# A change to a kernel

A Trainium2 kernel in Tile for eight cores. Each change is traced through the code before it is run; then its result is given, and at the end why.

## The inputs

From the reference program:

~~~python
D_MODEL = 1024
BATCH = 1
SEQ = 256
DEPTH = 1
CTX_LEN = 256
GRID_W = 64
N_MOD = 6
EPS = 1e-6
A_HEADS = 8
A_HEAD_DIM = 128
A_WIDTH = A_HEADS * A_HEAD_DIM
A_CHUNK = 64
B_GROUPS = 8
B_GROUP_DIM = 128
B_WIDTH = B_GROUPS * B_GROUP_DIM
B_CHUNK = 128
B_ROWS_PER_CHUNK = B_CHUNK // GRID_W
N_EXPERTS = 32
TOP_K = 4
D_EXPERT = 1024
SWIGLU_LIMIT = 7.0
SWIGLU_ALPHA = 1.702
MOE_BLOCK = 256
SPLITS = (A_WIDTH, A_WIDTH, A_WIDTH, A_WIDTH, A_WIDTH, B_WIDTH, B_WIDTH, D_MODEL, D_MODEL)
IN_WIDTH = 5 * A_WIDTH + 2 * B_WIDTH + 2 * D_MODEL
kernel_name = "hybrid_hgrn2_chunkmlp_moe_dit_block"
_drawn_inputs = setup_float32
def setup_float32(seed: int = 0) -> dict:
    key = jax.random.key(0)
    ks = jax.random.split(key, 24)
    nrm = lambda k, shape, s: s * jax.random.normal(k, shape, jnp.float32)
    L, E, F = DEPTH, N_EXPERTS, D_EXPERT
    return {
        'x': nrm(ks[0], (BATCH, SEQ, D_MODEL), 1.0),
        'c': nrm(ks[1], (BATCH, D_MODEL), 1.0),
        'ctx': nrm(ks[2], (BATCH, CTX_LEN, D_MODEL), 1.0),
        'c_ctx': nrm(ks[3], (D_MODEL,), 1.0),
        'norm1_g': 1.0 + nrm(ks[4], (L, D_MODEL), 0.02),
        'norm2_g': 1.0 + nrm(ks[5], (L, D_MODEL), 0.02),
        'w_mod': nrm(ks[6], (L, D_MODEL, N_MOD * D_MODEL), 0.5 * D_MODEL ** -0.5),
        'b_mod': nrm(ks[7], (L, N_MOD * D_MODEL), 0.02),
        'w_in': nrm(ks[8], (L, D_MODEL, IN_WIDTH), D_MODEL ** -0.5),
        'lb_fwd': nrm(ks[9], (L + 1, A_WIDTH), 0.1),
        'lb_bwd': nrm(ks[10], (L + 1, A_WIDTH), 0.1),
        'gnorm_g': 1.0 + nrm(ks[11], (L, A_HEAD_DIM), 0.02),
        'w_s': nrm(ks[12], (L, B_GROUPS, B_CHUNK, B_CHUNK), B_CHUNK ** -0.5),
        'b_s': nrm(ks[13], (L, B_GROUPS, B_CHUNK), 0.02),
        'w_branch_a': nrm(ks[14], (L, A_WIDTH, D_MODEL), A_WIDTH ** -0.5),
        'w_branch_b': nrm(ks[15], (L, B_WIDTH, D_MODEL), B_WIDTH ** -0.5),
        'w_out': nrm(ks[16], (L, D_MODEL, D_MODEL), D_MODEL ** -0.5),
        'w_router': nrm(ks[17], (L, D_MODEL, E), D_MODEL ** -0.5),
        'b_router': nrm(ks[18], (L, E), 0.01),
        'w1': nrm(ks[19], (L, E, D_MODEL, 2 * F), D_MODEL ** -0.5),
        'b1': nrm(ks[20], (L, E, 2 * F), 0.02),
        'w2': nrm(ks[21], (L, E, F, D_MODEL), F ** -0.5),
        'b2': nrm(ks[22], (L, E, D_MODEL), 0.02),
        'final_g': 1.0 + nrm(ks[23], (D_MODEL,), 0.02),
    }
def setup_float32(seed=0):
    import zlib
    import numpy as np
    out = dict(_drawn_inputs(seed))
    spreads = {}
    factors = {'ctx': 8.0,
     'c_ctx': 8.0,
     'norm1_g': 7.722,
     'norm2_g': 15.235,
     'lb_fwd': 8.0,
     'lb_bwd': 8.0,
     'gnorm_g': 8.0,
     'b_s': 8.0,
     'b_router': 38.012,
     'b1': 30.936,
     'b2': 64.0,
     'final_g': 8.121}
    for name, (base, spread) in spreads.items():
        noise = np.random.default_rng([zlib.crc32(name.encode()), seed]).standard_normal(out[name].shape)
        drawn = base * np.exp(spread * noise) if base else spread * noise
        out[name] = __import__('jax').numpy.asarray(drawn.astype(out[name].dtype))
    for name, factor in factors.items():
        out[name] = (out[name] * factor).astype(out[name].dtype)
    return out
def setup_inputs():
    return {k: jnp.asarray(v).astype(jnp.bfloat16) for k, v in setup_float32(0).items()}
~~~

## The kernel

This version passes the check below. Parts that the changes do not touch are left out, as marked.

~~~python
from concourse import mybir
import concourse.bass as bass
from concourse.kernels.custom_comms.mesh import (
    tile_mesh_einops_device,
)
BF = mybir.dt.bfloat16
F32 = mybir.dt.float32
I32 = mybir.dt.int32
U32 = mybir.dt.uint32
A = mybir.ActivationFunctionType
OP = mybir.AluOpType
AX = mybir.AxisListType
GROUPS = [list(range(8))]
C8 = ("core_a", "core_b", "hbm")
EPS = 1e-6
CAP = 64
DED = 12
NB = (6, 2, 3)
def input_shard_spec():
    return {
        "w_mod": (None, None, C8),
        "b_mod": (None, C8),
        "lb_fwd": (None, C8),
        "lb_bwd": (None, C8),
        "w_s": (None, C8, None, None),
        "b_s": (None, C8, None),
        "w_branch_a": (None, None, C8),
        "w_branch_b": (None, None, C8),
        "w_out": (None, None, C8),
        "w_router": (None, C8, None),
        "w1": (None, C8, None, None),
        "b1": (None, C8, None),
        "w2": (None, C8, None, None),
        "b2": (None, C8, None),
    }
def kernel(tc, ins, outs):
    nc = tc.nc
    V, S, T, G, SY = nc.vector, nc.scalar, nc.tensor, nc.gpsimd, nc.sync
    out = outs[0]
    SYNC = mybir.DependencyInfo(mybir.DependencyClass.Sync, mybir.DependencyReason.DATA)
    def gather(dst, src, pat, stream=None):
        tile_mesh_einops_device(tc, dst, src, repeat=pat, replica_groups=GROUPS, stream=stream)
    def rsq(dst, src, eps):
        G.tensor_scalar(dst, src, eps, None, OP.add)
        G.tensor_tensor(dst, dst, negh[:, 0:dst.shape[1]], OP.pow)
    pid_v = nc.vector.partition_id()
    pid_sp = nc.sync.partition_id()
    with tc.sbuf_pool(name="const", bufs=1) as cp, tc.sbuf_pool(name="wt", bufs=DED) as wp, tc.sbuf_pool(name="early", bufs=1) as pe:
        xg = cp.tile([128, 8, 194], F32, name="xg")
        with tc.sbuf_pool(name="ph1", bufs=1) as p1, tc.psum_pool(name="ps1", bufs=7) as pp1:
            def bank(dt=F32, shape=(128, 512), name="bk"):
                return pp1.tile(list(shape), dt, name=name, tag="bk")
            xt = pe.tile([128, 4, 1024], BF, name="xt", tag="E2")
            SY.dma_start(out=xt[:, 0:2], in_=ins["x"][0].rearrange("(t p) d -> p t d", p=128))
            rows = p1.tile([16, 128], BF, name="rows")
# ... lines 56 to 58 left out
            wm = pe.tile([128, 8, 768], BF, name="wm", tag="E1")
# ... lines 60 to 62 left out
            bm = p1.tile([6, 128], BF, name="bm")
            rowb = p1.tile([21, 128], BF, name="rowb")
# ... lines 65 to 67 left out
            wr = p1.tile([128, 32], BF, name="wr")
            SY.dma_start(out=wr[:], in_=ins["w_router"][0])
            wi = pe.tile([128, 9, 8, 128], BF, name="wi", tag="E4")
            winv = ins["w_in"][0].rearrange("(k p) (s h c) -> p k s h c", p=128, s=9, h=8)
            ORDER = [6, 5, 2, 3, 0, 1, 4, 7, 8]
# ... lines 73 to 76 left out
            ws = p1.tile([128, 128], BF, name="ws")
            late += [SY.dma_start(out=ws[:], in_=ins["w_s"][0, 0])]
            bsr = p1.tile([1, 128], BF, name="bsr")
            late += [SY.dma_start(out=bsr[:], in_=ins["b_s"][0])]
            wbb = p1.tile([128, 8, 128], BF, name="wbb")
            late += [SY.dma_start(out=wbb[:], in_=ins["w_branch_b"][0].rearrange("(k p) c -> p k c", p=128))]
            wba = p1.tile([128, 8, 128], BF, name="wba")
            late += [SY.dma_start(out=wba[:], in_=ins["w_branch_a"][0].rearrange("(k p) c -> p k c", p=128))]
            xs = p1.tile([128, 2, 128], BF, name="xs")
            late += [SY.dma_start(out=xs[:], in_=ins["x"][0].rearrange("(t p) (h c) -> p t h c", p=128, h=8)[:, :, bass.ds(pid_sp, 1), :].rearrange("p t o c -> p t (o c)"))]
            wo = p1.tile([128, 8, 128], BF, name="wo")
            late += [SY.dma_start(out=wo[:], in_=ins["w_out"][0].rearrange("(k p) c -> p k c", p=128))]
            brt = cp.tile([128, 32], BF, name="brt")
            late += [SY.dma_start(out=brt[:], in_=ins["b_router"][:, :].broadcast_to([128, 32]))]
            b1t = cp.tile([4, 2048], BF, name="b1t")
            late += [SY.dma_start(out=b1t[:], in_=ins["b1"][0])]
            b2t = cp.tile([4, 1024], BF, name="b2t")
            late += [SY.dma_start(out=b2t[:], in_=ins["b2"][0])]
            fgr = cp.tile([128, 256], BF, name="fgr")
            late += [SY.dma_start(out=fgr[:], in_=ins["final_g"].rearrange("(q n) -> q n", q=4).unsqueeze(0).broadcast_to([32, 4, 256]))]
            pieces = {}
            def after(dma, *prods):
                for p in prods:
                    tc.add_manual_dep(dma.ins, p.ins.name, SYNC, reason="exchange first")
            def load(n, tile=None, prods=()):
                e, j = n // 12, n % 12
                if tile is None:
                    tile = wp.tile([128, 2048], BF, name="wt", tag="wt")[:]
                if j < 8:
                    i = SY.dma_start(out=tile, in_=ins["w1"][0, e].rearrange("(k p) f -> p k f", p=128)[:, j])
                else:
                    m = j - 8
                    i = SY.dma_start(out=tile.rearrange("p (a f) -> p a f", a=2), in_=ins["w2"][0, e].rearrange("(k p) f -> p k f", p=128)[:, 2 * m:2 * m + 2])
                after(i, *prods)
                pieces[e, j] = tile
            nxt = 0
            idb = cp.tile([128, 128], BF, name="idb")
            G.memset(idb[:], 1.0)
            G.affine_select(out=idb[:], in_=idb[:], pattern=[[-1, 128]], compare_op=OP.is_equal, fill=0.0, base=0, channel_multiplier=1)
            idf = p1.tile([128, 128], F32, name="idf")
            G.memset(idf[:], 1.0)
            G.affine_select(out=idf[:], in_=idf[:], pattern=[[-1, 128]], compare_op=OP.is_equal, fill=0.0, base=0, channel_multiplier=1)
            onesb = cp.tile([128, 128], BF, name="onesb")
            G.memset(onesb[:], 1.0)
            onesm = cp.tile([128, 128], BF, name="onesm")
            G.memset(onesm[:], 1.0 / 128)
            negh = cp.tile([128, 2], F32, name="negh")
            G.memset(negh[:], -0.5)
            epst = cp.tile([128, 1], F32, name="epst")
            G.memset(epst[:], EPS)
            onesf = cp.tile([128, 128], F32, name="onesf")
            G.memset(onesf[:], 1.0)
            sel6 = p1.tile([6, 6, 2, 2], BF, name="sel6")
            G.memset(sel6[:], 0.0)
            G.memset(sel6[:, :, 0], 1.0)
            G.affine_select(out=sel6[:], in_=sel6[:], pattern=[[-1, 6], [0, 4]], compare_op=OP.is_equal, fill=0.0, base=0, channel_multiplier=1)
            mF = p1.tile([128, 64], I32, name="mF")
            mB = p1.tile([128, 64], I32, name="mB")
            G.memset(mF[:], 1)
            G.memset(mB[:], 1)
            for b in range(2):
                G.affine_select(out=mF[64 * b:64 * b + 64], in_=mF[64 * b:64 * b + 64], pattern=[[1, 64]], compare_op=OP.is_ge, fill=0.0, base=0, channel_multiplier=-1)
                G.affine_select(out=mB[64 * b:64 * b + 64], in_=mB[64 * b:64 * b + 64], pattern=[[-1, 64]], compare_op=OP.is_ge, fill=0.0, base=0, channel_multiplier=1)
            with tc.manual_schedule(engines={mybir.EngineType.Activation, mybir.EngineType.PE, mybir.EngineType.DVE}):
                S.preload_act_table_set("sigmoid_and_others")
                S.dma_start(out=bm[:], in_=ins["b_mod"][0].rearrange("(k p) -> k p", p=128))
                S.dma_start(out=rowb[0:8, :], in_=ins["norm1_g"][0].rearrange("(k p) -> k p", p=128))
                S.dma_start(out=rowb[8:16, :], in_=ins["norm2_g"][0].rearrange("(k p) -> k p", p=128))
                pr = bank(BF, (128, 16), "pr")
                T.transpose(pr[:], rows[:], idb[0:16, 0:16])
                ssq = p1.tile([128, 4], F32, name="ssq")
                rs1 = p1.tile([128, 4], F32, name="rs1")
                junk = p1.tile([128, 1024], BF, name="junk", tag="T4")
                xn = pe.tile([128, 4, 1024], F32, name="xn", tag="E3")
                def norm(h):
                    for t in (2 * h, 2 * h + 1):
                        S.activation(junk[:], xt[:, t], A.Square, scale=1.0 / 32, accum_out=ssq[:, t:t + 1])
                    rsq(rs1[:, 2 * h:2 * h + 2], ssq[:, 2 * h:2 * h + 2], EPS)
                    for t in (2 * h, 2 * h + 1):
                        V.tensor_scalar(xn[:, t], xt[:, t], rs1[:, t:t + 1], None, OP.mult)
                ccol = p1.tile([128, 16], F32, name="ccol")
                csg = p1.tile([128, 16], F32, name="csg")
                sc = p1.tile([128, 2, 2, 8], BF, name="sc")
# ... lines 160 to 166 left out
                pt = {}
                def turn(k, ts):
                    if k not in pt:
                        pt[k] = bank(F32, (128, 512), "pt")
                    for t in ts:
                        T.transpose(pt[k][:, 128 * t:128 * t + 128], xn[:, t, 128 * k:128 * k + 128], idf[:])
                for k in range(5):
                    turn(k, (0, 1))
# ... lines 175 to 179 left out
                msg1 = p1.tile([128, 12], F32, name="msg1")
# ... lines 181 to 183 left out
                modg = cp.tile([128, 8, 12], F32, name="modg")
# ... lines 185 to 189 left out
                cols = cp.tile([128, 21], F32, name="cols")
                V.tensor_copy(cols[:], prb[:])
                dl = p1.tile([128, 2], F32, name="dl")
                V.tensor_tensor(dl[:], cols[:, 16:20:2], cols[:, 17:20:2], OP.subtract)
                lb = p1.tile([128, 2], F32, name="lb")
                olb = p1.tile([128, 2], F32, name="olb")
                nolb = p1.tile([128, 2], F32, name="nolb")
# ... lines 197 to 200 left out
                A1 = p1.tile([128, 2, 8], F32, name="A1")
                for c in range(2):
                    V.scalar_tensor_tensor(A1[:, c], mod[:, 8:16, c], 1.0, cols[:, 0:8], OP.add, OP.mult)
                A2 = cp.tile([128, 8], F32, name="A2")
                own = p1.tile([128, 3], F32, name="own")
                hT = pe.tile([128, 8, 512], BF, name="hT", tag="E2")
                def zA(s, n, ps=None):
                    ps = bank(F32, (128, n), "z")[:] if ps is None else ps
                    for k in range(8):
                        T.matmul(ps, wi[:, s, k], hT[:, k, 0:n], start=(k == 0), stop=(k == 7), skip_group_check=True)
                    return ps
# ... lines 212 to 222 left out
                er = p1.tile([128, 256], F32, name="er", tag="Ta")
                S.activation(er[:], pv[:].rearrange("p t c -> p (t c)"), A.Erf, scale=0.7071067811865476)
                eu = p1.tile([128, 256], F32, name="eu", tag="Tc")
                S.activation(eu[:], pu_[:], A.Erf, scale=0.7071067811865476)
                vg = p1.tile([128, 2, 128], F32, name="vg")
                V.scalar_tensor_tensor(vg[:].rearrange("p t c -> p (t c)"), er[:], 1.0, pv[:].rearrange("p t c -> p (t c)"), OP.add, OP.mult)
                msg2 = p1.tile([128, 12], F32, name="msg2")
                for t in range(2):
                    m2 = V.bn_stats(msg2[:, 6 * t:6 * t + 6], vg[:, t])
                for i in late:
                    after(i, m2)
                for _ in range(NB[0]):
                    load(nxt, None, (m2,))
                    nxt += 1
                stg = p1.tile([128, 8, 12], F32, name="stg")
                gather(stg[:], msg2[:], "R p f -> S p R f", stream="s")
                triu = cp.tile([128, 128], BF, name="triu")
                G.memset(triu[:], 1.0)
                G.affine_select(out=triu[:], in_=triu[:], pattern=[[1, 128]], compare_op=OP.is_ge, fill=0.0, base=0, channel_multiplier=-1)
                sel4 = cp.tile([4, 4, CAP], BF, name="sel4")
                G.memset(sel4[:], 1.0)
                G.affine_select(out=sel4[:], in_=sel4[:], pattern=[[-1, 4], [0, CAP]], compare_op=OP.is_equal, fill=0.0, base=0, channel_multiplier=1)
                iot = cp.tile([128, CAP], F32, name="iot")
                G.iota(out=iot[:], pattern=[[1, CAP]], base=1, channel_multiplier=0, allow_small_or_imprecise_dtypes=True)
                ioe = cp.tile([128, 32], F32, name="ioe")
                G.iota(out=ioe[:], pattern=[[1, 32]], base=0, channel_multiplier=0, allow_small_or_imprecise_dtypes=True)
                bq = cp.tile([128, 128], F32, name="bq")
                G.memset(bq[:], 1.0)
                G.affine_select(out=bq[:], in_=bq[:], pattern=[[-4, 32], [0, 4]], compare_op=OP.is_ge, fill=0.0, base=0, channel_multiplier=1)
                G.affine_select(out=bq[:], in_=bq[:], pattern=[[4, 32], [0, 4]], compare_op=OP.is_ge, fill=0.0, base=3, channel_multiplier=-1)
                SC = p1.tile([128, 2, 256], BF, name="SC")
                G.memset(SC[:], 0.0)
                kh = p1.tile([128, 2, 256], BF, name="kh")
                G.memset(kh[:], 0.0)
                Xc = p1.tile([128, 2, 2, 257], F32, name="Xc")
                G.memset(Xc[:, :, :, 0:1], 0.0)
                ug = p1.tile([128, 256], F32, name="ug")
                V.scalar_tensor_tensor(ug[:], eu[:], 1.0, pu_[:], OP.add, OP.mult)
                V.scalar_tensor_tensor(A2[:], mod[:, 32:40, 0], 1.0, cols[:, 8:16], OP.add, OP.mult)
                V.tensor_copy(own[:, 0:1], mod[:, bass.ds(pid_v + 16, 1), 0])
                V.tensor_copy(own[:, 1:2], A2[:, bass.ds(pid_v, 1)])
                V.tensor_copy(own[:, 2:3], mod[:, bass.ds(pid_v + 24, 1), 0])
                wrs = p1.tile([128, 32], F32, name="wrs")
                V.tensor_scalar(wrs[:], wr[:], own[:, 1:2], None, OP.mult)
                wrf = p1.tile([128, 32], F32, name="wrf")
                V.tensor_copy(wrf[:], wr[:])
                s2b = p1.tile([128, 128], F32, name="s2b")
                V.tensor_scalar(s2b[:], onesf[:], own[:, 2:3], None, OP.mult)
                sg = p1.tile([128, 2, 512], F32, name="sg", tag="T4")
                kl = p1.tile([128, 2, 2, 512], F32, name="kl", tag="KL")
# ... lines 273 to 279 left out
                def sigm(name, ps):
                    u = p1.tile([128, 256], F32, name=name)
                    V.tensor_scalar(u[:], ps, -43.0, None, OP.max)
                    S.activation(u[:], u[:], A.Exp, scale=-1.0)
                    S.activation(u[:], u[:], A.Ln, bias=onesf[:, 0:1])
                    S.activation(u[:], u[:], A.Exp, scale=-1.0)
                    return u
                pzq = zA(0, 256)
                qq = sigm("qq", pzq)
                de = p1.tile([128, 4, 2, 256], F32, name="de", tag="DE")
# ... lines 290 to 294 left out
                g3 = p1.tile([128, 3, 2, 4], F32, name="g3")
                def scan(d, c):
                    V.tensor_tensor_scan(Xc[:, d, c, 1:257], onesf[:, 0:1].broadcast_to([128, 256]), lf[:, d, 256 * c:256 * c + 256], 0.0, OP.mult, OP.add)
                for d in range(2):
# ... lines 299 to 309 left out
                qs = p1.tile([128, 2, 256], BF, name="qs")
                ks = p1.tile([128, 2, 256], BF, name="ks")
                qb = p1.tile([128, 2, 256], BF, name="qb")
                ke = p1.tile([128, 2, 256], BF, name="ke")
                kd = p1.tile([128, 2, 256], BF, name="kd")
# ... lines 315 to 323 left out
                vt = p1.tile([128, 4, 128], BF, name="vt")
                S.copy(vt[:], pvt[:])
                pzo = zA(4, 256)
                pzg = pp1.tile([128, 2, 256], F32, name="pzg", tag="gate", bufs=1)
                for i in range(2):
                    for k in range(8):
                        T.matmul(pzg[:, i], wi[:, 7 + i, k], hT[:, k, 0:256], start=(i == 0 and k == 0), stop=(k == 7), skip_group_check=True)
                for d in range(2):
                    scan(d, 1)
                S.activation(Ec[:, 0], Xc[:, 0, 1, 1:257], A.Exp, scale=-1.0, bias=Xc[:, 0, 1, 256:257])
                S.activation(Ec[:, 1], Xc[:, 1, 1, 0:256], A.Exp)
                kT = p1.tile([128, 8, 128], BF, name="kT")
                def turnk(h, src):
                    pk = bank(BF, (128, 4, 128), "pk")
                    for d in range(2):
                        for t in range(2):
                            T.transpose(pk[:, 2 * d + t], src[:, d, 128 * t:128 * t + 128], idb[:])
                    V.tensor_copy(kT[:, h:h + 4], pk[:])
                turnk(0, ke)
                V.tensor_tensor(Ep, Ep, qq[:].unsqueeze(1).broadcast_to([128, 2, 256]), OP.mult)
                S.copy(qs[:], Ep)
                V.tensor_tensor(kd[:], Ec, kk[:, :, 256:512], OP.mult)
                so = sigm("so", pzo)
                V.scalar_tensor_tensor(so[:], so[:], cols[:, 20:21], pzo, OP.mult, OP.mult)
                pu = [bank(F32, (128, 4, 128), "pu%d" % b) for b in range(2)]
                for n in range(3):
                    for d in range(2):
                        c = n if d == 0 else 3 - n
                        r = slice(64 * (c % 2), 64 * (c % 2) + 64)
                        T.matmul(pu[c % 2][:, 2 * d + c // 2], kT[r, 2 * d + c // 2], vt[r, c // 2], start=True, stop=True)
                turnk(4, kd)
                ps0 = bank(F32, (128, 2, 128), "ps0")
                for d in range(2):
                    for t in range(2):
                        T.matmul(ps0[:, d], kT[:, 4 + 2 * d + t], vt[:, 2 + t], start=(t == 0 and d == 0), stop=(t == 1), skip_group_check=True)
                pw = bank(BF, (128, 128), "pw")
                T.transpose(pw[:], ws[:], idb[:])
                wsT = p1.tile([128, 128], BF, name="wsT")
                V.tensor_copy(wsT[:], pw[:])
                mv = p1.tile([128, 2, 2], F32, name="mv")
                rv = p1.tile([128, 2], F32, name="rv")
                vn = p1.tile([128, 2, 128], BF, name="vn")
                for t in range(2):
                    V.bn_aggr(mv[:, t], stg[:, :, 6 * t:6 * t + 6])
                rsq(rv[:], mv[:, :, 1], 4 * EPS)
                for d in range(2):
                    hv = slice(32 * d, 32 * d + 32)
                    V.tensor_copy(kh[:, d].rearrange("p (c t) -> p c t", t=64)[:, :, hv], En[:, d].rearrange("p (c t) -> p c t", t=64)[:, :, hv])
                St = p1.tile([128, 4, 2, 128], F32, name="St", tag="T4")
                Sp = p1.tile([128, 4, 2, 128], BF, name="Sp")
                V.tensor_copy(St[:, 0], ps0[:])
                S.copy(Sp[:, 0], ps0[:])
                for n in range(1, 4):
                    for d in range(2):
                        c = n - 1 if d == 0 else 4 - n
                        V.scalar_tensor_tensor(St[:, n, d], St[:, n - 1, d], g3[:, 2, d, c:c + 1], pu[c % 2][:, 2 * d + c // 2], OP.mult, OP.add)
                    S.copy(Sp[:, n], St[:, n])
                V.tensor_tensor(qb[:].rearrange(by, t=64), Ep.rearrange(by, t=64), gq, OP.mult)
                for d in range(2):
                    psc = bank(F32, (128, 4, 64), "psc")
                    for c in range(4):
                        for h in range(2):
                            src = kh if h == d else ks
                            T.matmul(psc[:, c, 32 * h:32 * h + 32], src[:, d, 128 * (c // 2):128 * (c // 2) + 128], qs[:, d, 64 * c + 32 * h:64 * c + 32 * h + 32], start=True, stop=True)
                    msk = mF if d == 0 else mB
                    scv = SC[:, d].rearrange("p (c t) -> p c t", t=64)
                    for b in range(2):
                        r = slice(64 * b, 64 * b + 64)
                        V.copy_predicated(scv[r, b:4:2], msk[r].unsqueeze(1).broadcast_to([64, 2, 64]), psc[r, b:4:2])
                psb = bank(F32, (128, 288), "psb")
                T.matmul(psb[:, 256:288], s2b[:], wrf[:], start=True, stop=True, skip_group_check=True)
                for t in range(2):
                    V.tensor_scalar(vn[:, t], vg[:, t], mv[:, t, 0:1], rv[:, t:t + 1], OP.subtract, OP.mult)
                    tt = slice(128 * t, 128 * t + 128)
                    T.matmul(psb[:, tt], vn[:, t], wsT[:], start=False, stop=False, skip_group_check=True)
                    T.matmul(psb[:, tt], onesb[0:1, :], bsr[:], start=False, stop=True, skip_group_check=True)
                msgb = p1.tile([128, 160], F32, name="msgb")
                V.scalar_tensor_tensor(msgb[:, 0:128].bitcast(BF), ug[:], 0.5, psb[:, 0:256], OP.mult, OP.mult)
                V.tensor_copy(msgb[:, 128:160], psb[:, 256:288])
                ygb = p1.tile([128, 8, 160], F32, name="ygb")
                gather(ygb[:], msgb[:], "R p f -> S p R f", stream="b")
                po = bank(F32, (128, 256), "po")
                for n in range(4):
# ... lines 407 to 414 left out
                osq = p1.tile([128, 256], BF, name="osq")
# ... lines 416 to 418 left out
                ro = p1.tile([128, 256], F32, name="ro")
# ... lines 420 to 422 left out
                msg3 = p1.tile([128, 256], BF, name="msg3")
                m3 = V.tensor_tensor(msg3[:], so[:], ro[:], OP.mult)
                yga = p1.tile([128, 8, 256], BF, name="yga")
# ... lines 426 to 430 left out
                gs = p1.tile([128, 2, 256], F32, name="gs")
# ... lines 432 to 436 left out
                xT = p1.tile([128, 256], F32, name="xT", tag="Ta")
# ... lines 438 to 447 left out
                msg4 = p1.tile([128, 256], BF, name="msg4")
                m4 = V.tensor_tensor(msg4[:], gs[:, 0], gs[:, 1], OP.add)
                mg = p1.tile([128, 8, 256], BF, name="mg")
# ... lines 451 to 454 left out
                pidf = cp.tile([128, 1], F32, name="pidf")
                V.tensor_scalar(pidf[:], ioe[:, bass.ds(pid_v, 1)], 16.0, None, OP.mult)
                iop = cp.tile([128, 16], F32, name="iop")
                G.iota(out=iop[:], pattern=[[-1, 16]], base=0, channel_multiplier=1, allow_small_or_imprecise_dtypes=True)
                mk8 = cp.tile([128, 8, 128], BF, name="mk8")
                G.memset(mk8[:], 0.0)
                for j in range(8):
                    V.tensor_scalar(mk8[:, j, j:128:8], iop[:], pidf[:], None, OP.is_equal)
                cb = cp.tile([128, 32], F32, name="cb")
                V.tensor_reduce(cb[:], ygb[:, :, 128:160].rearrange("p r n -> p n r"), AX.X, OP.add)
                V.tensor_tensor(cb[:], cb[:], brt[:], OP.add)
                pmx = bank(F32, (128, 256), "pmx")
                for r in range(8):
                    T.matmul(pmx[:], wo[:, r], mg[:, r], start=(r == 0), stop=(r == 7))
                xN = p1.tile([128, 2, 128], F32, name="xN", tag="Tb")
                xNb = p1.tile([128, 2, 128], BF, name="xNb")
                xq = p1.tile([128, 2, 128], BF, name="xq")
                msg5 = p1.tile([128, 194], F32, name="msg5")
# ... lines 473 to 485 left out
                g2l = cp.tile([128, 256], F32, name="g2l")
                pg = bank(F32, (128, 2, 128), "pg")
                dg = p1.tile([128, 2, 32, 4], F32, name="dg")
# ... lines 489 to 495 left out
            for tag, cnt in (("E1", 3), ("E3", 4), ("E4", 4), ("E2", 2)):
                big = pe.tile([128, cnt, 2048], BF, name="w" + tag, tag=tag)
# ... lines 498 to 500 left out
        with tc.sbuf_pool(name="ph2", bufs=1) as p2, tc.psum_pool(name="ps2", bufs=1) as pp2:
            acc = [[pp2.tile([128, 512], F32, name="acc%d%d" % (t, h)) for h in range(2)] for t in range(2)]
            def bank2(dt=F32, shape=(128, 512), name="b2"):
                return pp2.tile(list(shape), dt, name=name, tag="b2", bufs=4)
            xgb = xg[:].rearrange("p r f -> p (r f)").bitcast(BF).rearrange("p (r f) -> p r f", r=8)
            st = p2.tile([128, 66], F32, name="st")
            V.tensor_reduce(st[:], xg[:, :, 128:194].rearrange("p r n -> p n r"), AX.X, OP.add)
            rs2 = p2.tile([128, 2], F32, name="rs2")
            S.activation(rs2[:], st[:, 32:66:33], A.Ln, bias=epst[:])
            S.activation(rs2[:], rs2[:], A.Exp, scale=-0.5)
            lg = p2.tile([128, 2, 32], F32, name="lg")
            m8 = p2.tile([128, 2, 8], F32, name="m8")
            ix = p2.tile([128, 2, 8], U32, name="ix")
# ... lines 514 to 517 left out
            xnb = p2.tile([128, 2, 8, 128], BF, name="xnb")
            for t in range(2):
                V.tensor_scalar(xnb[:, t], xgb[:, :, 128 * t:128 * t + 128], rs2[:, t:t + 1], None, OP.mult)
            ixf = p2.tile([128, 2, 4], F32, name="ixf")
            V.tensor_copy(ixf[:], ix[:, :, 0:4])
            nm = p2.tile([128, 2], F32, name="nm")
            V.tensor_scalar(nm[:], m8[:, :, 0], -1.0, None, OP.mult)
            ex = p2.tile([128, 2, 32], F32, name="ex")
            for t in range(2):
                S.activation(ex[:, t], lg[:, t], A.Exp, bias=nm[:, t:t + 1])
            hit = p2.tile([128, 8, 32], F32, name="hit")
            V.tensor_tensor(hit[:], ioe[:].unsqueeze(1).broadcast_to([128, 8, 32]), ixf[:].rearrange("p t j -> p (t j)").unsqueeze(2).broadcast_to([128, 8, 32]), OP.is_equal)
            mk = p2.tile([128, 2, 32], F32, name="mk")
            V.tensor_reduce(mk[:], hit[:].rearrange("p (t j) e -> p t e j", t=2), AX.X, OP.add)
            V.tensor_tensor(ex[:], ex[:], mk[:], OP.mult)
            sm = p2.tile([128, 2], F32, name="sm")
            V.tensor_reduce(sm[:], ex[:], AX.X, OP.add)
            V.reciprocal(sm[:], sm[:])
            mo = p2.tile([128, 2, 4], BF, name="mo")
            V.tensor_copy(mo[:], mk[:, :, bass.ds(pid_v * 4, 4)])
            wo_ = p2.tile([128, 2, 4], F32, name="wo_")
# ... lines 539 to 543 left out
            sl = p2.tile([128, 2, 4], F32, name="sl")
            V.tensor_tensor(sl[:], prk[:], mo[:], OP.mult)
            OH = p2.tile([128, 8, CAP], BF, name="OH")
            V.tensor_tensor(OH[:], iot[:].unsqueeze(1).broadcast_to([128, 8, CAP]), sl[:].rearrange("p t e -> p (t e)").unsqueeze(2).broadcast_to([128, 8, CAP]), OP.is_equal)
            OW = p2.tile([128, 8, CAP], BF, name="OW")
            G.tensor_tensor(OW[:], OH[:], wo_[:].rearrange("p t e -> p (t e)").unsqueeze(2).broadcast_to([128, 8, CAP]), OP.mult)
            hg = p2.tile([128, 8, 4, CAP], BF, name="hg")
# ... lines 551 to 563 left out
            cw = p2.tile([128, 2, 2, 128], BF, name="cw")
# ... lines 565 to 569 left out
            xown = p2.tile([128, 256], F32, name="xown")
            S.copy(xown[:], pxo[:])
            with tc.manual_schedule(engines={mybir.EngineType.Activation}):
                ysb = [p2.tile([128, 1024], BF, name="ysb%d" % q) for q in range(2)]
                for e in range(4):
# ... lines 575 to 583 left out
                    gt = p2.tile([128, 8, CAP], F32, name="gt", bufs=2)
                    sgm = p2.tile([128, 8, CAP], F32, name="sgm", bufs=2)
                    li = p2.tile([128, 8, CAP], F32, name="li", bufs=2)
                    ac = p2.tile([128, 8, CAP], BF, name="ac", bufs=2)
                    for f in range(2):
                        v = slice(4 * f, 4 * f + 4)
                        V.tensor_scalar(gt[:, v], zg[:, v], 7.0, None, OP.min)
                        S.activation(sgm[:, v], gt[:, v], A.Sigmoid, scale=1.702)
                        V.tensor_scalar(li[:, v], zl[:, v], 7.0, -7.0, OP.min, OP.max)
                        V.scalar_tensor_tensor(li[:, v], li[:, v], 1.0, gt[:, v], OP.add, OP.mult)
                        V.tensor_tensor(ac[:, v], li[:, v], sgm[:, v], OP.mult)
                    r = slice(64 * (e % 2), 64 * (e % 2) + 64)
                    py = [bank2(F32, (128, 512), "py%d" % h) for h in range(2)]
                    for h in range(2):
# ... lines 598 to 617 left out
                S.preload_act_table_set("natural_log_exp_and_others")
                msg6 = p2.tile([128, 8, 256], BF, name="msg6")
                for t in range(2):
                    for h in range(2):
                        dst = msg6[:, 4 * t + 2 * h:4 * t + 2 * h + 2].rearrange("p q n -> p (q n)")
                        if h:
                            S.copy(dst, acc[t][h][:])
                        else:
                            V.tensor_copy(dst, acc[t][h][:])
                rx = p2.tile([128, 8, 256], BF, name="rx")
# ... lines 628 to 631 left out
                red = p2.tile([128, 256], F32, name="red")
                V.tensor_tensor(red[:], pz[:], g2l[:], OP.mult)
                V.tensor_tensor(red[:], red[:], xown[:], OP.add)
                fsq = p2.tile([128, 256], F32, name="fsq")
                fss = p2.tile([128, 1], F32, name="fss")
                S.activation(fsq[:], red[:], A.Square, scale=1.0 / 32, accum_out=fss[:])
                V.tensor_tensor(red[:], red[:], fgr[:], OP.mult)
                pf = bank2(F32, (128, 1), "pf")
                T.matmul(pf[:], bq[:], fss[:], start=True, stop=True)
                rf = p2.tile([128, 1], F32, name="rf")
                S.activation(rf[:], pf[:], A.Ln, bias=epst[:])
                S.activation(rf[:], rf[:], A.Exp, scale=-0.5)
                res = p2.tile([128, 256], BF, name="res")
                V.tensor_scalar(res[:], red[:], rf[:], None, OP.mult)
                fin = p2.tile([128, 8, 256], BF, name="fin")
                gather(fin[:], res[:], "R p f -> S p R f", stream="f")
                ov = out[0].rearrange("(R tl) (q n) -> (tl q) R n", R=8, q=4)
                SY.dma_start(out=ov, in_=fin[:])
~~~

## The check

Each version is built for the chip and then run in the instruction-level simulator with its race detector on. The run must end, and the outputs must be finite and agree with the reference within bounds. A version can fail by a data race, a semaphore race, a deadlock, NaN or inf, wrong values, a read of memory that it has not written, or a refusal by the build. The simulator fills memory that was never written with NaN and refuses most reads of bytes that still belong to an earlier tile. Tile gives a tile its slot at its first write; tiles of one tag take their slots in the order in which the code first writes them, while other ready work may be reordered; a deadlock over slots is found when the kernel is built.

## Change 1, to the kernel above

~~~diff
--- before.py
+++ after.py
@@ -15,7 +15,7 @@
 EPS = 1e-6
 CAP = 64
 DED = 12
-NB = (6, 2, 3)
+NB = (7, 2, 3)
 def input_shard_spec():
     return {
         "w_mod": (None, None, C8),
@@ -42,7 +42,7 @@
         tile_mesh_einops_device(tc, dst, src, repeat=pat, replica_groups=GROUPS, stream=stream)
     def rsq(dst, src, eps):
         G.tensor_scalar(dst, src, eps, None, OP.add)
-        G.tensor_tensor(dst, dst, negh[:, 0:dst.shape[1]], OP.pow)
+        return G.tensor_tensor(dst, dst, negh[:, 0:dst.shape[1]], OP.pow)
     pid_v = nc.vector.partition_id()
     pid_sp = nc.sync.partition_id()
     with tc.sbuf_pool(name="const", bufs=1) as cp, tc.sbuf_pool(name="wt", bufs=DED) as wp, tc.sbuf_pool(name="early", bufs=1) as pe:
@@ -111,29 +111,29 @@
                 pieces[e, j] = tile
             nxt = 0
             idb = cp.tile([128, 128], BF, name="idb")
-            G.memset(idb[:], 1.0)
+            V.memset(idb[:], 1.0)
             G.affine_select(out=idb[:], in_=idb[:], pattern=[[-1, 128]], compare_op=OP.is_equal, fill=0.0, base=0, channel_multiplier=1)
             idf = p1.tile([128, 128], F32, name="idf")
-            G.memset(idf[:], 1.0)
+            V.memset(idf[:], 1.0)
             G.affine_select(out=idf[:], in_=idf[:], pattern=[[-1, 128]], compare_op=OP.is_equal, fill=0.0, base=0, channel_multiplier=1)
             onesb = cp.tile([128, 128], BF, name="onesb")
-            G.memset(onesb[:], 1.0)
+            V.memset(onesb[:], 1.0)
             onesm = cp.tile([128, 128], BF, name="onesm")
-            G.memset(onesm[:], 1.0 / 128)
+            V.memset(onesm[:], 1.0 / 128)
             negh = cp.tile([128, 2], F32, name="negh")
-            G.memset(negh[:], -0.5)
+            V.memset(negh[:], -0.5)
             epst = cp.tile([128, 1], F32, name="epst")
-            G.memset(epst[:], EPS)
+            V.memset(epst[:], EPS)
             onesf = cp.tile([128, 128], F32, name="onesf")
-            G.memset(onesf[:], 1.0)
+            V.memset(onesf[:], 1.0)
             sel6 = p1.tile([6, 6, 2, 2], BF, name="sel6")
-            G.memset(sel6[:], 0.0)
-            G.memset(sel6[:, :, 0], 1.0)
+            V.memset(sel6[:], 0.0)
+            V.memset(sel6[:, :, 0], 1.0)
             G.affine_select(out=sel6[:], in_=sel6[:], pattern=[[-1, 6], [0, 4]], compare_op=OP.is_equal, fill=0.0, base=0, channel_multiplier=1)
             mF = p1.tile([128, 64], I32, name="mF")
             mB = p1.tile([128, 64], I32, name="mB")
-            G.memset(mF[:], 1)
-            G.memset(mB[:], 1)
+            V.memset(mF[:], 1)
+            V.memset(mB[:], 1)
             for b in range(2):
                 G.affine_select(out=mF[64 * b:64 * b + 64], in_=mF[64 * b:64 * b + 64], pattern=[[1, 64]], compare_op=OP.is_ge, fill=0.0, base=0, channel_multiplier=-1)
                 G.affine_select(out=mB[64 * b:64 * b + 64], in_=mB[64 * b:64 * b + 64], pattern=[[-1, 64]], compare_op=OP.is_ge, fill=0.0, base=0, channel_multiplier=1)
@@ -147,11 +147,13 @@
                 ssq = p1.tile([128, 4], F32, name="ssq")
                 rs1 = p1.tile([128, 4], F32, name="rs1")
                 junk = p1.tile([128, 1024], BF, name="junk", tag="T4")
+                junk2 = p1.tile([128, 1024], BF, name="junk2", tag="DE")
                 xn = pe.tile([128, 4, 1024], F32, name="xn", tag="E3")
+                nrm = []
                 def norm(h):
-                    for t in (2 * h, 2 * h + 1):
-                        S.activation(junk[:], xt[:, t], A.Square, scale=1.0 / 32, accum_out=ssq[:, t:t + 1])
-                    rsq(rs1[:, 2 * h:2 * h + 2], ssq[:, 2 * h:2 * h + 2], EPS)
+                    S.activation(junk[:], xt[:, 2 * h], A.Square, scale=1.0 / 32, accum_out=ssq[:, 2 * h:2 * h + 1])
+                    V.tensor_tensor_reduce(junk2[:], xt[:, 2 * h + 1], xt[:, 2 * h + 1], 1.0 / 1024, 0.0, OP.mult, OP.add, ssq[:, 2 * h + 1:2 * h + 2])
+                    nrm.append(rsq(rs1[:, 2 * h:2 * h + 2], ssq[:, 2 * h:2 * h + 2], EPS))
                     for t in (2 * h, 2 * h + 1):
                         V.tensor_scalar(xn[:, t], xt[:, t], rs1[:, t:t + 1], None, OP.mult)
                 ccol = p1.tile([128, 16], F32, name="ccol")
@@ -164,6 +166,32 @@
                 V.tensor_copy(sc[:, 0].rearrange("p c k -> p (c k)"), csg[:])
                 V.tensor_tensor(sc[:, 1].rearrange("p c k -> p (c k)"), csg[:], sc[:, 0].rearrange("p c k -> p (c k)"), OP.subtract)
                 norm(1)
+                def later(inst):
+                    after(inst, nrm[1])
+                triu = cp.tile([128, 128], BF, name="triu")
+                V.memset(triu[:], 1.0)
+                later(G.affine_select(out=triu[:], in_=triu[:], pattern=[[1, 128]], compare_op=OP.is_ge, fill=0.0, base=0, channel_multiplier=-1))
+                sel4 = cp.tile([4, 4, CAP], BF, name="sel4")
+                V.memset(sel4[:], 1.0)
+                later(G.affine_select(out=sel4[:], in_=sel4[:], pattern=[[-1, 4], [0, CAP]], compare_op=OP.is_equal, fill=0.0, base=0, channel_multiplier=1))
+                iot = cp.tile([128, CAP], F32, name="iot")
+                later(G.iota(out=iot[:], pattern=[[1, CAP]], base=1, channel_multiplier=0, allow_small_or_imprecise_dtypes=True))
+                ioe = cp.tile([128, 32], F32, name="ioe")
+                later(G.iota(out=ioe[:], pattern=[[1, 32]], base=0, channel_multiplier=0, allow_small_or_imprecise_dtypes=True))
+                bq = cp.tile([128, 128], F32, name="bq")
+                V.memset(bq[:], 1.0)
+                later(G.affine_select(out=bq[:], in_=bq[:], pattern=[[-4, 32], [0, 4]], compare_op=OP.is_ge, fill=0.0, base=0, channel_multiplier=1))
+                later(G.affine_select(out=bq[:], in_=bq[:], pattern=[[4, 32], [0, 4]], compare_op=OP.is_ge, fill=0.0, base=3, channel_multiplier=-1))
+                SC = p1.tile([128, 2, 256], BF, name="SC")
+                V.memset(SC[:], 0.0)
+                kh = p1.tile([128, 2, 256], BF, name="kh")
+                V.memset(kh[:], 0.0)
+                Xc = p1.tile([128, 2, 2, 257], F32, name="Xc")
+                V.memset(Xc[:, :, :, 0:1], 0.0)
+                iop = cp.tile([128, 16], F32, name="iop")
+                later(G.iota(out=iop[:], pattern=[[-1, 16]], base=0, channel_multiplier=1, allow_small_or_imprecise_dtypes=True))
+                mk8 = cp.tile([128, 8, 128], BF, name="mk8")
+                V.memset(mk8[:], 0.0)
                 pt = {}
                 def turn(k, ts):
                     if k not in pt:
@@ -236,26 +264,6 @@
                     nxt += 1
                 stg = p1.tile([128, 8, 12], F32, name="stg")
                 gather(stg[:], msg2[:], "R p f -> S p R f", stream="s")
-                triu = cp.tile([128, 128], BF, name="triu")
-                G.memset(triu[:], 1.0)
-                G.affine_select(out=triu[:], in_=triu[:], pattern=[[1, 128]], compare_op=OP.is_ge, fill=0.0, base=0, channel_multiplier=-1)
-                sel4 = cp.tile([4, 4, CAP], BF, name="sel4")
-                G.memset(sel4[:], 1.0)
-                G.affine_select(out=sel4[:], in_=sel4[:], pattern=[[-1, 4], [0, CAP]], compare_op=OP.is_equal, fill=0.0, base=0, channel_multiplier=1)
-                iot = cp.tile([128, CAP], F32, name="iot")
-                G.iota(out=iot[:], pattern=[[1, CAP]], base=1, channel_multiplier=0, allow_small_or_imprecise_dtypes=True)
-                ioe = cp.tile([128, 32], F32, name="ioe")
-                G.iota(out=ioe[:], pattern=[[1, 32]], base=0, channel_multiplier=0, allow_small_or_imprecise_dtypes=True)
-                bq = cp.tile([128, 128], F32, name="bq")
-                G.memset(bq[:], 1.0)
-                G.affine_select(out=bq[:], in_=bq[:], pattern=[[-4, 32], [0, 4]], compare_op=OP.is_ge, fill=0.0, base=0, channel_multiplier=1)
-                G.affine_select(out=bq[:], in_=bq[:], pattern=[[4, 32], [0, 4]], compare_op=OP.is_ge, fill=0.0, base=3, channel_multiplier=-1)
-                SC = p1.tile([128, 2, 256], BF, name="SC")
-                G.memset(SC[:], 0.0)
-                kh = p1.tile([128, 2, 256], BF, name="kh")
-                G.memset(kh[:], 0.0)
-                Xc = p1.tile([128, 2, 2, 257], F32, name="Xc")
-                G.memset(Xc[:, :, :, 0:1], 0.0)
                 ug = p1.tile([128, 256], F32, name="ug")
                 V.scalar_tensor_tensor(ug[:], eu[:], 1.0, pu_[:], OP.add, OP.mult)
                 V.scalar_tensor_tensor(A2[:], mod[:, 32:40, 0], 1.0, cols[:, 8:16], OP.add, OP.mult)
@@ -328,6 +336,16 @@
                 for i in range(2):
                     for k in range(8):
                         T.matmul(pzg[:, i], wi[:, 7 + i, k], hT[:, k, 0:256], start=(i == 0 and k == 0), stop=(k == 7), skip_group_check=True)
+                pw = bank(BF, (128, 128), "pw")
+                T.transpose(pw[:], ws[:], idb[:])
+                wsT = p1.tile([128, 128], BF, name="wsT")
+                V.tensor_copy(wsT[:], pw[:])
+                mv = p1.tile([128, 2, 2], F32, name="mv")
+                rv = p1.tile([128, 2], F32, name="rv")
+                vn = p1.tile([128, 2, 128], BF, name="vn")
+                for t in range(2):
+                    V.bn_aggr(mv[:, t], stg[:, :, 6 * t:6 * t + 6])
+                rsq(rv[:], mv[:, :, 1], 4 * EPS)
                 for d in range(2):
                     scan(d, 1)
                 S.activation(Ec[:, 0], Xc[:, 0, 1, 1:257], A.Exp, scale=-1.0, bias=Xc[:, 0, 1, 256:257])
@@ -342,43 +360,12 @@
                 turnk(0, ke)
                 V.tensor_tensor(Ep, Ep, qq[:].unsqueeze(1).broadcast_to([128, 2, 256]), OP.mult)
                 S.copy(qs[:], Ep)
+                G.tensor_tensor(qb[:].rearrange(by, t=64), Ep.rearrange(by, t=64), gq, OP.mult)
                 V.tensor_tensor(kd[:], Ec, kk[:, :, 256:512], OP.mult)
                 so = sigm("so", pzo)
-                V.scalar_tensor_tensor(so[:], so[:], cols[:, 20:21], pzo, OP.mult, OP.mult)
-                pu = [bank(F32, (128, 4, 128), "pu%d" % b) for b in range(2)]
-                for n in range(3):
-                    for d in range(2):
-                        c = n if d == 0 else 3 - n
-                        r = slice(64 * (c % 2), 64 * (c % 2) + 64)
-                        T.matmul(pu[c % 2][:, 2 * d + c // 2], kT[r, 2 * d + c // 2], vt[r, c // 2], start=True, stop=True)
-                turnk(4, kd)
-                ps0 = bank(F32, (128, 2, 128), "ps0")
-                for d in range(2):
-                    for t in range(2):
-                        T.matmul(ps0[:, d], kT[:, 4 + 2 * d + t], vt[:, 2 + t], start=(t == 0 and d == 0), stop=(t == 1), skip_group_check=True)
-                pw = bank(BF, (128, 128), "pw")
-                T.transpose(pw[:], ws[:], idb[:])
-                wsT = p1.tile([128, 128], BF, name="wsT")
-                V.tensor_copy(wsT[:], pw[:])
-                mv = p1.tile([128, 2, 2], F32, name="mv")
-                rv = p1.tile([128, 2], F32, name="rv")
-                vn = p1.tile([128, 2, 128], BF, name="vn")
-                for t in range(2):
-                    V.bn_aggr(mv[:, t], stg[:, :, 6 * t:6 * t + 6])
-                rsq(rv[:], mv[:, :, 1], 4 * EPS)
                 for d in range(2):
                     hv = slice(32 * d, 32 * d + 32)
                     V.tensor_copy(kh[:, d].rearrange("p (c t) -> p c t", t=64)[:, :, hv], En[:, d].rearrange("p (c t) -> p c t", t=64)[:, :, hv])
-                St = p1.tile([128, 4, 2, 128], F32, name="St", tag="T4")
-                Sp = p1.tile([128, 4, 2, 128], BF, name="Sp")
-                V.tensor_copy(St[:, 0], ps0[:])
-                S.copy(Sp[:, 0], ps0[:])
-                for n in range(1, 4):
-                    for d in range(2):
-                        c = n - 1 if d == 0 else 4 - n
-                        V.scalar_tensor_tensor(St[:, n, d], St[:, n - 1, d], g3[:, 2, d, c:c + 1], pu[c % 2][:, 2 * d + c // 2], OP.mult, OP.add)
-                    S.copy(Sp[:, n], St[:, n])
-                V.tensor_tensor(qb[:].rearrange(by, t=64), Ep.rearrange(by, t=64), gq, OP.mult)
                 for d in range(2):
                     psc = bank(F32, (128, 4, 64), "psc")
                     for c in range(4):
@@ -390,6 +377,12 @@
                     for b in range(2):
                         r = slice(64 * b, 64 * b + 64)
                         V.copy_predicated(scv[r, b:4:2], msk[r].unsqueeze(1).broadcast_to([64, 2, 64]), psc[r, b:4:2])
+                pu = [bank(F32, (128, 4, 128), "pu%d" % b) for b in range(2)]
+                for n in range(3):
+                    for d in range(2):
+                        c = n if d == 0 else 3 - n
+                        r = slice(64 * (c % 2), 64 * (c % 2) + 64)
+                        T.matmul(pu[c % 2][:, 2 * d + c // 2], kT[r, 2 * d + c // 2], vt[r, c // 2], start=True, stop=True)
                 psb = bank(F32, (128, 288), "psb")
                 T.matmul(psb[:, 256:288], s2b[:], wrf[:], start=True, stop=True, skip_group_check=True)
                 for t in range(2):
@@ -397,6 +390,20 @@
                     tt = slice(128 * t, 128 * t + 128)
                     T.matmul(psb[:, tt], vn[:, t], wsT[:], start=False, stop=False, skip_group_check=True)
                     T.matmul(psb[:, tt], onesb[0:1, :], bsr[:], start=False, stop=True, skip_group_check=True)
+                turnk(4, kd)
+                ps0 = bank(F32, (128, 2, 128), "ps0")
+                for d in range(2):
+                    for t in range(2):
+                        T.matmul(ps0[:, d], kT[:, 4 + 2 * d + t], vt[:, 2 + t], start=(t == 0 and d == 0), stop=(t == 1), skip_group_check=True)
+                St = p1.tile([128, 4, 2, 128], F32, name="St", tag="T4")
+                Sp = p1.tile([128, 4, 2, 128], BF, name="Sp")
+                S.copy(Sp[:, 0], ps0[:])
+                for n in range(1, 4):
+                    for d in range(2):
+                        c = n - 1 if d == 0 else 4 - n
+                        V.scalar_tensor_tensor(St[:, n, d], St[:, n - 1, d], g3[:, 2, d, c:c + 1], pu[c % 2][:, 2 * d + c // 2], OP.mult, OP.add)
+                    S.copy(Sp[:, n], St[:, n])
+                V.scalar_tensor_tensor(so[:], so[:], cols[:, 20:21], pzo, OP.mult, OP.mult)
                 msgb = p1.tile([128, 160], F32, name="msgb")
                 V.scalar_tensor_tensor(msgb[:, 0:128].bitcast(BF), ug[:], 0.5, psb[:, 0:256], OP.mult, OP.mult)
                 V.tensor_copy(msgb[:, 128:160], psb[:, 256:288])
@@ -454,10 +461,6 @@
                     nxt += 1
                 pidf = cp.tile([128, 1], F32, name="pidf")
                 V.tensor_scalar(pidf[:], ioe[:, bass.ds(pid_v, 1)], 16.0, None, OP.mult)
-                iop = cp.tile([128, 16], F32, name="iop")
-                G.iota(out=iop[:], pattern=[[-1, 16]], base=0, channel_multiplier=1, allow_small_or_imprecise_dtypes=True)
-                mk8 = cp.tile([128, 8, 128], BF, name="mk8")
-                G.memset(mk8[:], 0.0)
                 for j in range(8):
                     V.tensor_scalar(mk8[:, j, j:128:8], iop[:], pidf[:], None, OP.is_equal)
                 cb = cp.tile([128, 32], F32, name="cb")
@@ -589,6 +592,8 @@
                         v = slice(4 * f, 4 * f + 4)
                         V.tensor_scalar(gt[:, v], zg[:, v], 7.0, None, OP.min)
                         S.activation(sgm[:, v], gt[:, v], A.Sigmoid, scale=1.702)
+                        if e == 3 and f == 1:
+                            S.preload_act_table_set("natural_log_exp_and_others")
                         V.tensor_scalar(li[:, v], zl[:, v], 7.0, -7.0, OP.min, OP.max)
                         V.scalar_tensor_tensor(li[:, v], li[:, v], 1.0, gt[:, v], OP.add, OP.mult)
                         V.tensor_tensor(ac[:, v], li[:, v], sgm[:, v], OP.mult)
@@ -615,7 +620,6 @@
                         for t in range(2):
                             for h in range(2):
                                 T.matmul(acc[t][h][:], cw[:, q, t], ysb[q][:, 512 * h:512 * h + 512], start=(q == 0), stop=(q == 1))
-                S.preload_act_table_set("natural_log_exp_and_others")
                 msg6 = p2.tile([128, 8, 256], BF, name="msg6")
                 for t in range(2):
                     for h in range(2):
@@ -634,16 +638,17 @@
                 V.tensor_tensor(red[:], red[:], xown[:], OP.add)
                 fsq = p2.tile([128, 256], F32, name="fsq")
                 fss = p2.tile([128, 1], F32, name="fss")
-                S.activation(fsq[:], red[:], A.Square, scale=1.0 / 32, accum_out=fss[:])
+                V.tensor_tensor_reduce(fsq[:], red[:], red[:], 1.0 / 1024, 0.0, OP.mult, OP.add, fss[:])
                 V.tensor_tensor(red[:], red[:], fgr[:], OP.mult)
                 pf = bank2(F32, (128, 1), "pf")
                 T.matmul(pf[:], bq[:], fss[:], start=True, stop=True)
                 rf = p2.tile([128, 1], F32, name="rf")
                 S.activation(rf[:], pf[:], A.Ln, bias=epst[:])
                 S.activation(rf[:], rf[:], A.Exp, scale=-0.5)
-                res = p2.tile([128, 256], BF, name="res")
-                V.tensor_scalar(res[:], red[:], rf[:], None, OP.mult)
-                fin = p2.tile([128, 8, 256], BF, name="fin")
-                gather(fin[:], res[:], "R p f -> S p R f", stream="f")
-                ov = out[0].rearrange("(R tl) (q n) -> (tl q) R n", R=8, q=4)
-                SY.dma_start(out=ov, in_=fin[:])
+                ov = out[0].rearrange("(R tl) (q g n) -> (tl q) R g n", R=8, q=4, g=2)
+                for g in range(2):
+                    res = p2.tile([128, 128], BF, name="res%d" % g)
+                    V.tensor_scalar(res[:], red[:, 128 * g:128 * g + 128], rf[:], None, OP.mult)
+                    fin = p2.tile([128, 8, 128], BF, name="fin%d" % g)
+                    gather(fin[:], res[:], "R p f -> S p R f", stream="f%d" % g)
+                    (SY, S)[g].dma_start(out=ov[:, :, g], in_=fin[:])
~~~

### Trace

1. Hunks in order.
- `NB` goes from (6, 2, 3) to (7, 2, 3): tag `wt`, 12 slots.
- `rsq` now returns its last instruction.
- Constant memsets move from `G` to `V`: idb, idf, onesb, onesm, negh, epst, onesf, sel6, mF, mB.
- `norm` puts the odd tile on `V.tensor_tensor_reduce` with a new `junk2`, tag `DE`, and collects `nrm`.
- triu, sel4, iot, ioe, bq, SC, kh, Xc, iop and mk8 are built right after `norm(1)`, their `G` instructions with `later` deps on `nrm[1]`. Their old places are deleted.
- The `pw`/`wsT`/`mv`/`rv` block moves up to just after the `pzg` matmuls.
- The `qb` product moves to `G`.
- The `pu`, `turnk(4, kd)`, `ps0`, `St`/`Sp` and `so` lines move below the `psc` loop, around `psb`.
- The final table preload moves into e = 3, f = 1.
- The last sum of squares goes to `V`; the result leaves in two halves through streams `f0` and `f1`.

2. `wt` slots. Does a seventh early load overfill the tag? 7 + 2 + 3 = 12, and `DED = 12` gives 12 slots. The batch totals fit. The placement of pieces after 12 rests on left-out lines, so only the count is settled.

3. Memsets on `V`, with `affine_select` following on `G`. `idb` is written by `V.memset(idb[:], 1.0)` and then read and rewritten in place by `G.affine_select`. This is a read-after-write between two engines on one tile, for which Tile emits the semaphore. `negh` is written by `V` before the first `rsq` reads it. SBUF is legal for both engines. Nothing reads these tiles before the memset in program order.

4. `norm`. `junk2` is 1024 × 2 = 2048 bytes per partition and `de` under `DE` is 4 × 2 × 256 × 4 = 8192 bytes, so the slot does not grow. `junk2` is first written in `norm`, before `de`, and is last used in `norm(1)`, so its release does not depend on `de`. The scale 1/1024 equals the square of the former 1/32, since Square applies after the scale. The accumulator `ssq` is F32. For h = 1 the columns are 2 (`S`) and 3 (`V`), both written before `rsq` reads 2:4. The sense of the argument order of `tensor_tensor_reduce` is not something the Trainium skill says; the positions scale, scalar, op0, op1, accumulator are consistent with their values.

5. `later(...)` uses `nrm[1]`. The call `norm(1)` stands just above; `norm(0)` lies in left-out lines. With both calls made, index 1 exists and comes earlier in code than every `later` instruction, so the edges point forward and close no cycle. `Xc` column 0, `SC`, `kh` and `mk8` are zeroed by `V` ahead of `scan`, `copy_predicated`, the `kh` copy and the `mk8` loop respectively. `ioe` and `iop` precede `pidf`.

6. The `pw` block moved up. `ws` is loaded by a `late` DMA that waits on `m2`, already issued on DVE. `stg` comes from the gather of `msg2`, also earlier. DVE in order now stalls at `bn_aggr` until that gather lands, but the gather needs no later DVE instruction of any core: `msg2` is complete before it. No cycle.

7. PSUM slots of tag `bk` (7 banks, with `gate` as the eighth). Could holding `pzo` past the `St` loop deadlock? The order of first writes is pzo, pw, pk, psc, psc, pu0, pu1, psb, pk, ps0. `pw` ends at the `wsT` copy, the first `pk` at its `kT` copy, each `psc` at its two `copy_predicated`. At `ps0` the tiles still needed are pzo, pu0, pu1, psb and ps0, five, plus the second `pk` if its copy is pending. Six fit in seven. Slots come from a free pool, so `psb` need not take the bank of `pzo`. `pzo` is released by `V.scalar_tensor_tensor(so[:], ...)` before `po` is needed. This closes on the visible tiles.

8. `G.tensor_tensor(qb[:]..., Ep..., gq, OP.mult)`. GpSimd cannot touch PSUM. `Ep` and `gq` are defined in left-out lines; `Ep` is overwritten by `V` and read by `S` in the printed lines. Whether both lie in SBUF is not printed; the tiles `de` and `g3` nearby are SBUF tiles. Nothing printed shows a fault.

9. The state recurrence. The removed block had
`V.tensor_copy(St[:, 0], ps0[:])`
`S.copy(Sp[:, 0], ps0[:])`.
The added block has `St = p1.tile(...)`, `Sp = p1.tile(...)`, `S.copy(Sp[:, 0], ps0[:])`, then the loop. Who writes `St[:, 0]`? By hand:
- n = 1, d = 0, c = 0: writes `St[:, 1, 0]`, reads `St[:, 0, 0]`, `g3[:, 2, 0, 0:1]` and `pu[0][:, 0]`.
- n = 1, d = 1, c = 3: writes `St[:, 1, 1]`, reads `St[:, 0, 1]`.
- n = 2 reads `St[:, 1]`, and n = 3 reads `St[:, 2]`; both were written by the trip before.
`n` starts at 1, so no trip writes index 0. `Sp[:, 0]` is another tile, in BF, and does not alias `St`. No left-out marker stands between the tile call and the loop, in either the kernel or the diff. Bytes 0 to 1023 per partition of `St` are therefore read with no writer under that name.

10. What do those bytes hold? `St` has tag `T4`, with `bufs=1`: `junk` (2048 bytes) and `sg` (2 × 512 × 4 = 4096 bytes) used the slot earlier, and `St` is 4 × 2 × 128 × 4 = 4096 bytes. `St` gets its slot at its first write, which is the n = 1 instruction itself. The 1024 bytes at index 0 still belong to `sg`. The simulator refuses such a read. It is met on every schedule, since DVE is scheduled by hand in this region and no other instruction writes that part.

11. The rest. `psb` still opens with `start=True` on columns 256:288 before the `start=False` matmuls, so the bank's bits are cleared first, which is one of the ways the Trainium skill's PSUM page gives for groups sharing a bank. `turnk(4, kd)` writes `kT` 4:8 before the `ps0` matmuls read it. The preload at e = 3, f = 1 follows the last printed Sigmoid, and the later printed uses are copies, Ln and Exp. For the output, `(q g n)` is 4 × 2 × 128 = 1024, `ov[:, :, g]` is [128, 8, 128] and matches `fin`, and the halves are disjoint.

12. Weighing. The certain fault is step 9: the seed of the state, `St[:, 0]`, lost its only write while the n = 1 trip still reads it. Slot and bank questions closed on the printed lines, and nothing seen precedes this at build. The forecast is a refused read of bytes that belong to another tile.

Verdict before the run: it reads memory that it has not written, or goes out of bounds (chance of passing: 3 in 100).

### Result

The version read memory that it had not written, or went out of bounds.

~~~text
concourse.bass_interp.WorkerFailure: Worker process crashed during simulation: 2 (exit code 1), 3 (exit code 1), 4 (exit code 1), 5 (exit code 1), 6 (exit code 1), 8 (exit code 1)
Worker 2 raised RuntimeError: Attempt to read data for sbuf tensor St_657 (id: 96) accessed memory that's potentially conflicting with
- sg_448 (line 279, id: 79)
(The other workers' errors are in this exception's `raised`, and on stderr.)
~~~

## Trying a fix

Step 9 found this fault: the run refuses a read through `St_657` because its bytes are potentially conflicting with `sg_448`, the earlier tile of tag `T4`, as step 10 says. A repair has to supply the lost write of `St[:, 0]` from `ps0`, ahead of the n = 1 trip.

~~~diff
--- before.py
+++ after.py
@@ -398,4 +398,5 @@
                 St = p1.tile([128, 4, 2, 128], F32, name="St", tag="T4")
                 Sp = p1.tile([128, 4, 2, 128], BF, name="Sp")
+                V.tensor_copy(St[:, 0], ps0[:])
                 S.copy(Sp[:, 0], ps0[:])
                 for n in range(1, 4):
~~~

The copy fills both directions of `St[:, 0]`, 256 F32 values per partition, and becomes the tile's first write, so the slot passes from `sg` before any read. `ps0` is in place and DVE may read PSUM. No slot or bank is added, and no instruction before `ps0` depends on the new one. The remaining risk is a second fault that the crash hid, in the moved blocks, the reductions on DVE or the split last gather. Chance of passing: 85 in 100.

The patched version passed the check.

The run confirms that the restored copy supplies the index that the first trip reads, and that the check found no second fault behind it; the patched version was not run on a chip. It cures the fault. It gives up one removal of the change, since the PSUM copy is back on DVE. No run tested the other hunks alone, so none of them is proven by itself.

## Why change 1 failed

By the check's rule, most reads of bytes that still belong to an earlier tile are refused, this one among them, and sharing a tag does not hand over their contents. In the kernel before the change, the copy from `ps0` wrote index 0 ahead of the first trip, and Tile ordered the loop's reads behind that write. The change dropped that copy and kept the reads.

A chip would be harmed (not run): the code would seed the recurrence with stale bytes, and these flow into `Sp[:, 1]` to `Sp[:, 3]`.

The trace in hindsight. Step 9 decided it, by asking who writes `St[:, 0]` and running the trips for n = 1, 2 and 3; step 10 named the owner of the bytes. Both hold. Step 5 rested on an unseen `norm(0)` call, and step 8 on unseen definitions of `Ep` and `gq`; step 4 took the argument order of `tensor_tensor_reduce` from its values. The patched version differs from the failing one by one line, so the rest of the change, these three places included, passed the check together with it; that says nothing about a chip.

To carry over. When a change moves a block that seeds a recurrence, list the writes of the old block against the new one and check that the index read by the first trip still has an earlier writer under that tile's name.
